# A change to a kernel

A Trainium2 kernel in raw Bass. Each change is traced through the code before it is run; then its result is given, and at the end why.

## The inputs

From the reference program:

~~~python
D_MODEL = 1024
BATCH = 1
SEQ = 1024
DEPTH = 2
DEC_BATCH = 1
DEC_SEQ = 64
PAST_LEN = 512
CHUNK = 64
WIDTH_A = 512
WIDTH_B = 512
MIX_WIDTH = WIDTH_A + WIDTH_B
SSM_GROUP_CH = 16
SSM_GROUPS = WIDTH_A // SSM_GROUP_CH
SSM_STATE = 64
POOL_WINDOWS = (2, 4, 8, 16)
POOL_GROUPS = len(POOL_WINDOWS)
POOL_GROUP_CH = WIDTH_B // POOL_GROUPS
POOL_HIST = max(POOL_WINDOWS) - 1
D_FF = 4 * D_MODEL
RMS_EPS = 1e-5
DT_MIN = 1e-3
DT_MAX = 1e-1
kernel_name = "s5_pool_hybrid_stream_step"
_drawn_inputs = setup_inputs
def setup_inputs(seed: int = 0) -> dict:
    key = jax.random.key(seed)
    ks = jax.random.split(key, 24)
    f32 = jnp.float32
    nrm = lambda k, s, sc: jax.random.normal(k, s, f32) * sc
    n_idx = jnp.arange(SSM_STATE, dtype=f32)
    lam_re = -0.5 + 0.01 * jax.random.normal(ks[5], (DEPTH, SSM_GROUPS, SSM_STATE), f32)
    lam_im = math.pi * n_idx[None, None, :] + 0.01 * jax.random.normal(ks[6], (DEPTH, SSM_GROUPS, SSM_STATE), f32)
    log_dt = jax.random.uniform(ks[7], (DEPTH, SSM_GROUPS), f32, math.log(DT_MIN), math.log(DT_MAX))
    return {
        "x_prompt": nrm(ks[0], (BATCH, SEQ, D_MODEL), 1.0),
        "x_sample": nrm(ks[1], (DEC_BATCH, DEC_SEQ, D_MODEL), 1.0),
        "state_ssm_re": nrm(ks[2], (DEPTH, DEC_BATCH, SSM_GROUPS, SSM_STATE), 0.1),
        "state_ssm_im": nrm(ks[3], (DEPTH, DEC_BATCH, SSM_GROUPS, SSM_STATE), 0.1),
        "state_pool": nrm(ks[4], (DEPTH, DEC_BATCH, POOL_HIST, WIDTH_B), 1.0),
        "g_mix": 1.0 + nrm(ks[8], (DEPTH, D_MODEL), 0.02),
        "g_ffn": 1.0 + nrm(ks[9], (DEPTH, D_MODEL), 0.02),
        "w_in": nrm(ks[10], (DEPTH, D_MODEL, MIX_WIDTH), D_MODEL ** -0.5),
        "ssm_lambda_re": lam_re,
        "ssm_lambda_im": lam_im,
        "ssm_log_dt": log_dt,
        "ssm_b_re": nrm(ks[11], (DEPTH, SSM_GROUPS, SSM_STATE, SSM_GROUP_CH), (2 * SSM_GROUP_CH) ** -0.5),
        "ssm_b_im": nrm(ks[12], (DEPTH, SSM_GROUPS, SSM_STATE, SSM_GROUP_CH), (2 * SSM_GROUP_CH) ** -0.5),
        "ssm_c_re": nrm(ks[13], (DEPTH, SSM_GROUPS, SSM_GROUP_CH, SSM_STATE), (2 * SSM_STATE) ** -0.5),
        "ssm_c_im": nrm(ks[14], (DEPTH, SSM_GROUPS, SSM_GROUP_CH, SSM_STATE), (2 * SSM_STATE) ** -0.5),
        "ssm_d": nrm(ks[15], (DEPTH, WIDTH_A), 1.0),
        "w_glu": nrm(ks[16], (DEPTH, WIDTH_A, WIDTH_A), WIDTH_A ** -0.5),
        "w_pool": nrm(ks[17], (DEPTH, POOL_GROUPS, POOL_GROUP_CH, POOL_GROUP_CH), POOL_GROUP_CH ** -0.5),
        "pool_scale": 1.0 + nrm(ks[18], (DEPTH, WIDTH_B), 0.05),
        "w_out": nrm(ks[19], (DEPTH, MIX_WIDTH, D_MODEL), MIX_WIDTH ** -0.5),
        "w_ff1": nrm(ks[20], (DEPTH, D_MODEL, D_FF), D_MODEL ** -0.5),
        "w_ff2": nrm(ks[21], (DEPTH, D_FF, D_MODEL), D_FF ** -0.5),
        "g_final": 1.0 + nrm(ks[22], (D_MODEL,), 0.02),
    }
def setup_inputs(seed=0):
    import zlib
    import numpy as np
    out = dict(_drawn_inputs(seed))
    spreads = {}
    factors = {'ssm_lambda_re': 3.14, 'ssm_c_re': 3.127, 'ssm_c_im': 3.169, 'g_final': 2.815}
    for name, (base, spread) in spreads.items():
        noise = np.random.default_rng([zlib.crc32(name.encode()), seed]).standard_normal(out[name].shape)
        drawn = base * np.exp(spread * noise) if base else spread * noise
        out[name] = __import__('jax').numpy.asarray(drawn.astype(out[name].dtype))
    for name, factor in factors.items():
        out[name] = (out[name] * factor).astype(out[name].dtype)
    return out
~~~

## The kernel

This version passes the check below. Parts that the changes do not touch are left out, as marked.

~~~python
from contextlib import ExitStack
import numpy as np
import concourse.bass as bass
from concourse import mybir
F32 = mybir.dt.float32
F32R = mybir.dt.float32r
ALU = mybir.AluOpType
ACT = mybir.ActivationFunctionType
P = 128
DM = 1024
LAYERS = 2
SEQ, DSEQ = 1024, 64
BLK = 8
JP, JS = SEQ // BLK, DSEQ // BLK
J = JP + JS
JW = J + 1
T = BLK * J
KD = DM // P
KA = 4
DFF = 4 * DM
GROUPS, CH, ST = 32, 16, 64
GP = GROUPS // 2
EPS = 1e-5
CHUNKS = ((0, 3), (3, 6), (6, 8))
WIDE = 3 * J
B_WIN, B_WOB, B_GLU, B_WOA, B_FF = 0, 8, 12, 14, 18
FFC = DFF // P // KD
NC = 2 * FFC
NB = B_FF + 2 * KD * FFC
T_WIN, T_POOL, T_WOB, T_GLU, T_WOA, T_FF = 0, 8, 12, 20, 24, 32
NT = T_FF + NC * (KA + KD)
NM = 17
C_LRE, C_LIM, C_LDT = 0, 16, 32
C_M = 48
C_BRE = C_M + NM * GP
C_BIM, C_CRE, C_CIM = C_BRE + 256, C_BRE + 512, C_BRE + 768
C_ID = C_BRE + 1024
C_HIST = C_ID + 128
C_RC = C_HIST + 64
NPP = C_RC + 64
L_FFN, L_NEXT, L_SCALE, NLP = 0, 8, 16, 20
D_D, D_INIT, ND = 0, 32, 64
TWO_PI = 6.283185307179586
C1 = 6.28125
# ... lines 45 to 50 stand in the diff
        order.extend(("sum", phase, c) for c in range(3))
    def turns(l, q):
        order.extend(("turn", l, q, ri) for ri in range(2))
    def kernels(l, q):
# ... lines 55 to 68 stand in the diff
        kernels(1, q)
    sums(2)
    for q in range(4):
        drives(1, q)
    sums(3)
    sums(4)
    return {name: n for n, name in enumerate(order)}
def hybrid_trunk(nc, x_in, w_blocks, w_pool, prep_in, gain0, layer_in, dstate_in,
                 y_out, pool_out, ssm_out):
    x_hist = nc.dram_tensor("x_kept", (KD, P, T), F32, kind="Internal").ap()
# ... lines 79 to 82 left out
    cy_dram = nc.dram_tensor("cy_dram", (LAYERS, P, GP, 2, P), F32, kind="Internal").ap()
    k_dram = nc.dram_tensor("k_dram", (LAYERS, CH, GROUPS, 240), F32, kind="Internal").ap()
    SM = small_numbers()
    with ExitStack() as ctx:
# ... lines 87 to 91 left out
        def sem(name):
            return ctx.enter_context(nc.semaphore(name))
# ... lines 94 to 103 left out
        H = KD * T
# ... lines 105 to 108 left out
        cy = at("carry_weights", 2 * H, [P, GP, 2, P])
        kin = at("intra_weights", 2 * H + 4096, [P, GROUPS, P])
# ... lines 111 to 167 left out
        A = R + 6144
        rms = at("rms", A, [P, T])
        late = at("dve_products_late", A, [P, 4, 4 * J])
        tr = at("work_r", A + 1088, [P, T])
        ts = at("work_s", A + 2176, [P, T])
        S = A + 3264
        ones = at("ones", S, [P, P])
# ... lines 175 to 177 left out
        eps_col = at("epsilon", S + 176, [P, 1])
        dd = at("d_and_init", S + 184, [P, ND])
        prep_of = [Prep(l) for l in range(LAYERS)]
        ps = [ctx.enter_context(nc.psum_tensor(f"tile{i}", [P, 3, 512], F32)) for i in range(2)]
# ... lines 182 to 185 left out
        tile_done = sem("tile_done")
        tile_free = sem("tile_free")
        small_done = sem("small_done")
        small_free = sem("small_free")
        carry_done = sem("carry_done")
        carry_free = sem("carry_free")
# ... lines 192 to 198 stand in the diff
        x_kept = sem("x_kept_s")
        rstd = sem("rstd")
# ... lines 201 to 206 stand in the diff
        wp_in = sem("wp_in")
        angles_made = sem("angles_made")
        tables_made = sem("tables_made")
# ... lines 210 to 218 left out
        cy_out = sem("cy_out")
        k_out = sem("k_out")
        zero_set = sem("zero_set")
        k_zero = sem("k_zero")
# ... lines 223 to 225 left out
        hist_out_s = sem("hist_out_s")
        diff_made = sem("diff_made")
        ybh_made = sem("ybh_made")
        x_back = [sem(f"x_back{i}") for i in range(KD)]
        cy_in = sem("cy_in")
        kin_in = sem("kin_in")
        scan_v = sem("scan_v")
        st_v = sem("st_v")
        fin_out = sem("fin_out")
# ... lines 235 to 249 left out
        def halves(tile, flat, also=()):
# ... lines 251 to 271 left out
        def _(sp):
            def fetch(b):
                l, n = divmod(b, NB)
                if b > 1:
                    sp.wait_ge(wlo_made, b - 1)
                cc, n = divmod(n - B_FF, 8)
                if cc < 0 or n < KA:
                    src = w_blocks[b if cc < 0 else l * NB + B_FF + 16 * (cc // 2) + KA * (cc % 2) + n]
                    sp.dma_start(raw[:, b % 2, :], src).then_inc(raw_landed[b % 2], 16)
                else:
                    m = l * NB + B_FF + 16 * (cc // 2) + KD + 2 * (n - KA)
                    cols = slice(512 * (cc % 2), 512 * (cc % 2) + 512)
                    sp.dma_start(raw[:, b % 2, :].rearrange("p (a n) -> p a n", a=2),
                                 w_blocks[m:m + 2, :, cols].rearrange("a p n -> p a n")
                                 ).then_inc(raw_landed[b % 2], 16)
            def store_u(l, q):
                sp.wait_ge(tile_free, l * NT + q + 1 + 2)
                sp.dma_start(ua_dram[q * P:(q + 1) * P].rearrange("a t j -> a (t j)"),
                             (tr, ts)[q % 2][:, :]).then_inc(ua_out, 16)
            def turn_u(l, q):
                sp.wait_ge(ua_out, 16 * (KA * l + q + 1))
                for tau in range(BLK):
                    sp.dma_start(ublk[CH * tau:CH * tau + CH, 8 * q:8 * q + 8, :],
# ... lines 295 to 305 stand in the diff
                for b in range(2, B_FF + 2):
                    if 4 <= b < 8:
                        store_u(l, b - 4)
                    fetch(LB + b)
                    if b == 3:
                        sp.wait_ge(h_made, l * 16 + 8)
                        sp.dma_start(lp[:, :], layer_in[l]).then_inc(lp_in, 16)
                        sp.dma_start(ph[:, :], prep_in[l, :, C_HIST:NPP]).then_inc(ph_in, 16)
                        if l:
                            sp.wait_ge(x_kept, 16 * KD)
# ... lines 316 to 339 stand in the diff
                            sp.dma_start(ya[:, q, :], ya_dram[q * P:(q + 1) * P].rearrange("a t j -> a (t j)")
                                         ).then_inc(ya_in[q], 16)
                for b in range(B_FF + 2, NB + 2):
                    if LB + b < LAYERS * NB:
                        fetch(LB + b)
                    if l == 0 and b == B_FF + 2:
                        sp.wait_ge(zlo_made, KA)
                        sp.wait_ge(st_v, 4)
                        load_prep(1)
                    if l == 0 and b == B_FF + 8 * 6:
                        sp.wait_ge(rot_out, 16)
                        sp.wait_ge(bt_out, 64)
                        sp.wait_ge(cy_out, 256)
                        sp.wait_ge(k_out, 256)
                        sp.dma_start(rot[:, :, :, :, :].rearrange("p h i g j -> p (h i g j)"), rot_dram).then_inc(rot_in, 16)
                        sp.dma_start(bt_all[:, :, :, :], bt_dram).then_inc(bt_in, 16)
        @block.tensor
        def _(pe):
            def products(tile, slot, col, k, xh, xl, first, last):
                for n, (wt, xt) in enumerate(((whi, xh), (whi, xl), (wlo, xh))):
                    lhs = wt[:, slot, col * P:(col + 1) * P]
                    for c, (a, b) in enumerate(CHUNKS):
                        mm = pe.matmul(ps[tile][:, c, 0:(b - a) * J], lhs, xt[:, k, a * J:b * J],
                                       start=(first and n == 0), stop=(last and n == 2))
                return mm
            def product(tile, slot, col0, n_k, xh, xl, ready=None, backwards=False):
                order = list(range(n_k))[::-1] if backwards else list(range(n_k))
                for k in order:
                    if ready:
                        ready(k)
                    mm = products(tile, slot, col0 + k, k, xh, xl, k == order[0], k == order[-1])
                mm.then_inc(tile_done, 1)
            def tile_at(n):
                pe.wait_ge(tile_free, n + 1)
            def block_at(b):
                pe.wait_ge(wlo_made, b + 1)
            def small_at(n):
                pe.wait_ge(small_free, n + 1)
                return sm[n % 2]
# ... lines 379 to 387 stand in the diff
                for ri in range(2):
                    out = small_at(SM["turn", l, q, ri])
                    for g in range(4):
                        mm = pe.transpose(out[:, g * P:(g + 1) * P],
                                          d.xq[:, ri, g, :, :].rearrange("p t c -> p (t c)"),
                                          d.pp[:, C_ID:C_ID + P])
                    mm.then_inc(small_done, 1)
            def kernels(l, q):
                d = prep_of[l]
                pe.wait_ge(y_quart, l * 4 + q + 1)
                for gl in range(2):
                    out = small_at(SM["kernel", l, q, gl])
                    rows = slice(ST * gl, ST * gl + ST)
                    for g in range(4):
                        for ri, b in enumerate((d.bbr, d.bbi)):
                            mm = pe.matmul(out[0:CH, g * P:(g + 1) * P], b[rows, 4 * q + g, :],
                                           d.yq[rows, ri, g, 0:BLK, :].rearrange("p t c -> p (t c)"),
                                           start=(ri == 0), stop=(ri == 1))
                    mm.then_inc(small_done, 1)
            def drives(l, q):
                pe.wait_ge(ublk_in[q], 16 * BLK * (l + 1))
                if l == 0:
                    pe.wait_ge(small_free, SM["turn", 0, q, 1] + 1 + 2)
                elif q == 0:
                    pe.wait_ge(bt_in, 16)
                for g in range(4):
# ... lines 414 to 416 left out
                    for gl in range(2):
                        for ri in range(2):
                            mm = pe.matmul(out[ST * gl:ST * gl + ST, ri * J:(ri + 1) * J],
                                           bt[:, ri, ST * gl:ST * gl + ST],
                                           ublk[:, 2 * (4 * q + g) + gl, :], start=True, stop=True)
                    mm.then_inc(small_done, 1)
            pe.wait_ge(ones_set, 1)
            for l in range(LAYERS):
                LB, LT = l * NB, l * NT
                for t in range(KD):
                    tile_at(LT + t)
                    block_at(LB + t)
# ... lines 429 to 447 stand in the diff
                for i in range(KA):
                    k = KA - 1 - i
                    tile_at(LT + T_POOL + i)
                    pe.wait_ge(diff_made, l * KA + i + 1)
                    for c, (a, b) in enumerate(CHUNKS):
                        out = ps[i % 2][:, c, 0:(b - a) * J].rearrange("p (t j) -> p t j", j=J)
                        pe.matmul(out[:, :, 0:JP], wp[:, k, :], ub[:, k, a:b, 2:2 + JP], start=True, stop=True)
                        mm = pe.matmul(out[:, :, JP:J], wp[:, k, :], ub[:, k, a:b, JP + 4:J + 4],
                                       start=True, stop=True)
                    mm.then_inc(tile_done, 1)
# ... lines 458 to 462 left out
                def wob(n):
                    half_tile(B_WOB, T_WOB, n, ybh, ybl, None if n else
                              lambda k: pe.wait_ge(tile_free, LT + T_POOL + KA - k + 2), True)
                def carry(q):
                    if q == 0:
                        pe.wait_ge(small_free, SM["drive", l, GP - 1] + 1 + 2)
                        if l == 0:
                            pe.wait_ge(small_free, SM["kernel", 0, 3, 1] + 1 + 2)
                        pe.wait_ge(kin_in, 16 * BLK * (l + 1))
                        pe.wait_ge(cy_in, 16 * (l + 1))
                    pe.wait_ge(st_v, l * 4 + q + 1)
                    for u in range(4 * q, 4 * q + 4):
# ... lines 475 to 478 left out
                        for i in range(2):
# ... lines 480 to 483 left out
                            mm = pe.matmul(out, cy[rows, g, 1, :], w[rows, g, 1, 0:J], start=False, stop=True)
                        mm.then_inc(carry_done, 1)
# ... lines 486 to 513 left out
                for cc in range(NC):
# ... lines 515 to 538 left out
                    for m in range(2):
                        products((n + m) % 2, 0, KA * m + KA - 1, KA - 1, ghi, glo, False, True).then_inc(tile_done, 1)
                    for m in range(2, KD):
# ... lines 542 to 545 left out
                        if l == 0 and m == 3 and cc in PREP_CHUNKS:
                            kernels(1, PREP_CHUNKS[cc])
            for c in range(3):
                sum_part(4, c)
        @block.scalar
        def _(act):
            act.sem_inc(small_free, 2)
# ... lines 553 to 555 left out
            def ahead(b, last_tile):
                if b < LAYERS * NB:
                    act.wait_ge(tile_done, last_tile + 1)
# ... lines 559 to 565 stand in the diff
                    act.activation(hhi[:, m, :], x[:, m, :], ACT.Copy, scale=gain[:, m:m + 1]).then_inc(hhi_made, 1)
# ... lines 567 to 572 stand in the diff
                    act.activation(rms[:, a * J:b * J], sm[n % 2][:, 0:(b - a) * J], ACT.Sqrt,
                                   scale=1.0 / DM, bias=eps_col[:, :]).then_inc(small_free, 1)
            def turns(l, q):
                d = prep_of[l]
                if l == 0 and q:
                    act.wait_ge(small_done, SM["drive", 0, 4 * q - 1] + 1)
# ... lines 579 to 583 left out
                for ri in range(2):
                    n = SM["turn", l, q, ri]
                    act.wait_ge(small_done, n + 1)
                    act.activation(d.bt[:, :, ri, :], sm[n % 2][:, :].rearrange("p (g n) -> p g n", n=P),
                                   ACT.Copy).then_inc(small_free, 1)
            def kernels(l, q):
                d = prep_of[l]
                if l * 4 + q:
                    act.wait_ge(k_out, 32 * (l * 4 + q))
                if l == 0 and q == 0:
                    act.wait_ge(ua_out, 16 * KA)
                for gl in range(2):
                    n = SM["kernel", l, q, gl]
                    act.wait_ge(small_done, n + 1)
                    act.activation(d.kst[:, gl, :, :], sm[n % 2][0:CH, :].rearrange("p (g n) -> p g n", n=P),
                                   ACT.Copy).then_inc(small_free, 1)
            def drives(l, q):
                for g in range(4 * q, 4 * q + 4):
                    n = SM["drive", l, g]
                    act.wait_ge(small_done, n + 1)
                    act.activation(w[:, g, :, 0:J], sm[n % 2][:, 0:2 * J].rearrange("p (r j) -> p r j", j=J),
                                   ACT.Copy).then_inc(small_free, 1)
            def exponents(l):
                d = prep_of[l]
                act.wait_ge(pp_in, 16 * (l + 1))
                act.activation(d.q[:, 0, :], d.pp[:, C_LDT:C_LDT + GP], ACT.Exp).then_inc(prep_a, 1)
            def sines(l):
                d = prep_of[l]
                act.wait_ge(angles_made, l + 1)
                act.activation(d.mag[:, :, :], d.mag[:, :, :], ACT.Exp).then_inc(prep_a, 1)
                act.activation(d.s[:, :, :], d.r[:, :, :], ACT.Sin).then_inc(prep_a, 1)
# ... lines 615 to 633 stand in the diff
                LB, LT = l * NB, l * NT
                for t in range(KD):
                    ahead(LB + t + 2, LT + t)
                    if t == 0:
                        roots(2 * l)
                    if l == 0:
                        if 3 <= t < 7:
# ... lines 641 to 648 stand in the diff
                act.dma_start(pool_out[l], hist[:, :, :, :, :].rearrange("p k t n j -> p (k t n j)")
                              ).then_inc(hist_out_s, 16)
                act.wait_ge(lp_in, 16 * (l + 1))
                for i in range(KA):
                    k = KA - 1 - i
                    act.wait_ge(tile_done, LT + T_POOL + i + 1)
                    for pt_, out in halves(ps[i % 2], ybh[:, k, :]):
                        ins = act.activation(out, pt_, ACT.Copy, scale=lp[:, L_SCALE + k:L_SCALE + k + 1])
                    ins.then_inc(ybh_made, 1)
                def wob_ahead(i):
                    ahead(LB + B_WOB + i + 2, LT + T_WOB + 2 * i + 1)
                def carried(q):
# ... lines 661 to 666 left out
                    for tau in range(BLK):
                        act.dma_start(ya_dram[q * P:(q + 1) * P, tau, :].rearrange("(g c) j -> c g j", c=CH),
                                      ublk[CH * tau:CH * tau + CH, 8 * q:8 * q + 8, :]).then_inc(ya_out[q], 16)
# ... lines 670 to 695 left out
                for m in range(KA):
                    act.wait_ge(tile_done, LT + T_GLU + m + 1)
# ... lines 698 to 702 left out
                    act.wait_ge(tile_free, LT + T_GLU + m + 1 + 2)
                    act.activation(yah[:, m, :], ya[:, m, :], ACT.Copy).then_inc(yah_made, 1)
                for m in range(KD):
                    act.wait_ge(tile_free, LT + T_WOA + m + 1 + 2)
# ... lines 707 to 710 left out
                for cc in range(NC):
                    for m in range(KA):
                        n = ff1_tile(l, cc, m)
                        act.wait_ge(tile_free, n + 1 + 2)
                        act.activation(ghi[:, m, :], tr[:, :], ACT.Square).then_inc(ghi_made, 1)
# ... lines 716 to 723 left out
                    for m in range(KD):
                        n = ff2_tile(l, cc, m)
                        if cc == NC - 1:
                            act.wait_ge(tile_free, n + 1 + 2)
# ... lines 728 to 740 left out
            act.wait_ge(hist_out_s, 16 * LAYERS)
            act.wait_ge(fin_out, 16 * LAYERS)
        @block.vector
        def _(v):
            step = Steps(v, dve)
            v.sem_inc(tile_free, 2)
# ... lines 747 to 756 left out
            def low_h(m, n, gain):
                v.wait_ge(hhi_made, n + 1)
                v.scalar_tensor_tensor(hlo[:, m, :], x[:, m, :], gain[:, m:m + 1], f32(hhi[:, m, :]),
# ... lines 760 to 766 stand in the diff
                return ap.unsqueeze(1).broadcast_to([P, n, GP])
            def angles(l):
                d = prep_of[l]
                lre, lim = d.pp[:, C_LRE:C_LRE + GP], d.pp[:, C_LIM:C_LIM + GP]
                ms = d.pp[:, C_M:C_M + NM * GP].rearrange("p (m g) -> p m g", g=GP)
                v.wait_ge(prep_a, l * 4 + 1)
                tt(d.q[:, 1, :], lre, d.q[:, 0, :], ALU.mult)
                tt(d.q[:, 2, :], lim, d.q[:, 0, :], ALU.mult)
                step.wait()
                tt(d.mag[:, :, :], ms, over(d.q[:, 1, :], NM), ALU.mult)
                tt(d.th[:, :, :], ms, over(d.q[:, 2, :], NM), ALU.mult)
                step.wait()
                step(v.tensor_scalar(d.k[:, :, :], d.th[:, :, :], 1.0 / TWO_PI, MAGIC, ALU.mult, ALU.add))
                step.wait()
                step(v.tensor_scalar(d.k[:, :, :], d.k[:, :, :], MAGIC, None, ALU.subtract))
                step.wait()
                step(v.scalar_tensor_tensor(d.r[:, :, :], d.k[:, :, :], -C1, d.th[:, :, :], ALU.mult, ALU.add))
                step.wait()
                step(v.scalar_tensor_tensor(d.r[:, :, :], d.k[:, :, :], -C2, d.r[:, :, :], ALU.mult, ALU.add))
                step.wait()
                step(v.scalar_tensor_tensor(d.r[:, :, :], d.k[:, :, :], -C3, d.r[:, :, :], ALU.mult, ALU.add))
                step.wait()
                v.tensor_scalar(d.r[:, :, :], d.r[:, :, :], 3.1415925, -3.1415925, ALU.min,
                                ALU.max).then_inc(angles_made, 1)
            def discretised(l):
# ... lines 792 to 797 stand in the diff
                step.wait()
                tt(d.pwr[:, :, :], d.mag[:, :, :], d.th[:, :, :], ALU.mult)
                tt(d.pwi[:, :, :], d.mag[:, :, :], d.s[:, :, :], ALU.mult)
                step(v.tensor_copy(rmag[:, :], d.mag[:, NM - 1, :]))
                step(v.tensor_copy(d.phase[:, 0, :], d.th[:, NM - 1, :]))
                step(v.tensor_copy(d.phase[:, 1, :], d.s[:, NM - 1, :]))
# ... lines 804 to 850 left out
            def rotations(l, piece):
# ... lines 852 to 874 left out
            def drive_weights(l, q):
                d = prep_of[l]
                if q:
                    v.wait_ge(small_done, SM["turn", l, q - 1, 1] + 1)
                if l and q == 0:
                    v.wait_ge(rot_out, 16)
                pr, pi = (t[:, 0:BLK, 4 * q:4 * q + 4].rearrange("p m g -> p g m").unsqueeze(3)
                          .broadcast_to([P, 4, BLK, CH]) for t in (d.pwr, d.pwi))
                br, bi = (t[:, 4 * q:4 * q + 4, :].unsqueeze(2).broadcast_to([P, 4, BLK, CH]) for t in (d.bbr, d.bbi))
                t0, t1 = (d.pt[:, i, 0:512].rearrange("p (g m c) -> p g m c", m=BLK, c=CH) for i in range(2))
                step.wait()
                tt(t0, pr, br, ALU.mult)
                tt(t1, pi, bi, ALU.mult)
                step.wait()
                tt(d.xq[:, 0, :, :, :], t0, t1, ALU.subtract)
                step.wait()
                tt(t0, pr, bi, ALU.mult)
                tt(t1, pi, br, ALU.mult)
                step.wait()
                v.tensor_tensor(d.xq[:, 1, :, :, :], t0, t1, ALU.add).then_inc(x_quart, 1)
                v.wait_ge(x_quart, l * 4 + q + 1)
            def carry_weights(l, q):
                d = prep_of[l]
                if q:
                    v.wait_ge(small_done, SM["kernel", l, q - 1, 1] + 1)
                    v.wait_ge(cy_out, 32 * (l * 4 + q))
                cr = d.pp[:, C_CRE:C_CRE + 256].rearrange("p (g c) -> p g c", c=CH)
                ci = d.pp[:, C_CIM:C_CIM + 256].rearrange("p (g c) -> p g c", c=CH)
                pr, pi = (t[:, BLK:2 * BLK + 1, 4 * q:4 * q + 4].rearrange("p m g -> p g m").unsqueeze(3)
                          .broadcast_to([P, 4, BLK + 1, CH]) for t in (d.pwr, d.pwi))
                t0, t1 = (d.pt[:, i, :].rearrange("p (g m c) -> p g m c", m=BLK + 1, c=CH) for i in range(2))
                ab = [[t[:, 4 * q:4 * q + 4, :].unsqueeze(2).broadcast_to([P, 4, BLK + 1, CH]) for t in pair]
                      for pair in ((cr, ci), (d.nci, cr))]
                step.wait()
                tt(t0, pr, ab[0][0], ALU.mult)
                tt(t1, pi, ab[0][1], ALU.mult)
                step.wait()
                tt(d.yq[:, 0, :, :, :], t0, t1, ALU.subtract)
                step.wait()
                tt(t0, pr, ab[1][0], ALU.mult)
                tt(t1, pi, ab[1][1], ALU.mult)
                step.wait()
                v.tensor_tensor(d.yq[:, 1, :, :, :], t0, t1, ALU.subtract).then_inc(y_quart, 1)
                v.wait_ge(y_quart, l * 4 + q + 1)
            def fix_kernel(l, q):
                d = prep_of[l]
                diag = d.diag[:, :].rearrange("p (g c) -> p g c", c=CH)
                eye = d.pp[0:CH, C_ID:C_ID + CH].unsqueeze(1).broadcast_to([CH, 8, CH])
                of = dd[0:CH, D_D + 8 * q:D_D + 8 * q + 8].unsqueeze(2).broadcast_to([CH, 8, CH])
                if q == 0:
                    v.wait_ge(dd_in, 16 * (l + 1))
                step.wait()
                tt(diag, eye, of, ALU.mult)
                step.wait()
                v.wait_ge(small_free, SM["kernel", l, q, 1] + 1 + 2)
                lag0 = d.kst[:, :, :, 0:CH].rearrange("p a g c -> p g a c")
                v.tensor_tensor(lag0, lag0, diag.rearrange("p (g a) c -> p g a c", a=2),
                                ALU.add).then_inc(k_fixed, 1)
# ... lines 933 to 969 left out
            def pre(l, q, tmp=scratch):
                v.wait_ge(small_free, SM["drive", l, 4 * q + 3] + 1 + 2)
                if l and q == 0:
                    v.wait_ge(rot_in, 16)
                if l == 0 and q % 2 == 0:
                    v.wait_ge(rot_made, q // 2 + 1)
                turned(q, -1, 0, tmp)
            def scan(l, q):
                if q == 0:
                    v.wait_ge(dd_in, 16 * (l + 1))
                step.wait()
                for g in range(4 * q, 4 * q + 4):
                    for ri in range(2):
                        step(v.tensor_tensor_scan(w[:, g, ri, 0:JP], rmag[:, g:g + 1].to_broadcast([P, JP]),
                                                  w[:, g, ri, 0:JP], 0.0, ALU.mult, ALU.add))
                        step(v.tensor_tensor_scan(w[:, g, ri, JP:J], rmag[:, g:g + 1].to_broadcast([P, JS]),
                                                  w[:, g, ri, JP:J], dd[:, D_INIT + ri * GP + g:D_INIT + ri * GP + g + 1],
                                                  ALU.mult, ALU.add))
            def post(l, q, tmp=late):
# ... lines 989 to 991 left out
                for s, j in enumerate((JP, J)):
# ... lines 993 to 997 left out
                v.wait_ge(st_v, l * 4 + q + 1)
                step.wait()
# ... lines 1000 to 1020 stand in the diff
                    v.wait_ge(tile_done, LT + t + 1)
                    if t >= 2:
                        v.wait_ge(ua_out, 16 * (KA * l + t - 1))
                    for pt_, out, r in halves(ps[t % 2], (tr, ts)[t % 2][:, :], (rms[:, :],)):
                        ins = v.tensor_tensor(out, pt_, r, ALU.mult)
                    ins.then_inc(tile_free, 1)
                    split_lo(LB + t + 2)
                def win_b(t):
                    k = KD - 1 - t
                    v.wait_ge(tile_done, LT + t + 1)
                    if l == 0 and t == KD - 1:
                        v.wait_ge(small_done, SM["turn", 0, 3, 1] + 1)
                    step(v.memset(ub[:, k, :, 0:2], 0.0))
                    if t == KA:
                        v.wait_ge(ph_in, 16 * (l + 1))
                    step(v.tensor_copy(ub[:, k, :, JP + 2:JP + 4],
                                       ph[:, 16 * k:16 * k + 16].rearrange("p (t j) -> p t j", j=2)))
                    for ch, (a, b) in (((0, 2), (0, 6)), ((2, 3), (6, 8))):
                        nt = (b - a) // (ch[1] - ch[0])
                        src = ps[t % 2][:, ch[0]:ch[1], 0:nt * J].rearrange("p c (t j) -> p c t j", j=J)
                        r = rms[:, a * J:b * J].rearrange("p (c t j) -> p c t j", t=nt, j=J)
                        dst = ub[:, k, a:b, :].rearrange("p (c t) j -> p c t j", t=nt)
                        for f, g in ((slice(0, JP), slice(2, JP + 2)), (slice(JP, J), slice(JP + 4, J + 4))):
                            ins = v.tensor_tensor(dst[:, :, :, g], src[:, :, :, f], r[:, :, :, f], ALU.mult)
                    ins.then_inc(tile_free, 1)
                    v.wait_ge(tile_free, LT + t + 1 + 2)
                    for n, e in ((0, JP), (1, J + 2)):
                        ins = v.tensor_copy(hist[:, k, :, n, :], ub[:, k, :, e:e + 2])
                    ins.then_inc(hist_made, 1)
                    split_lo(LB + t + 2)
                def y_b(i):
# ... lines 1052 to 1056 left out
                    ins.then_inc(tile_free, 1)
                def add_to_x(n, m):
                    v.wait_ge(tile_done, n + 1)
                    for pt_, xt in halves(ps[n % 2], x[:, m, :]):
                        ins = v.tensor_tensor(xt, pt_, xt, ALU.add)
                    ins.then_inc(tile_free, 1)
                def wob(m):
                    v.wait_ge(x_back[m], 16 * (l + 1))
                    add_to_x(LT + T_WOB + m, m)
                    if m % 2 and m < 7:
                        split_lo(LB + B_WOB + m // 2 + 2)
# ... lines 1068 to 1074 stand in the diff
                    drive_weights(0, 0)
                    win_a(2)
# ... lines 1077 to 1106 stand in the diff
                    pre(0, 2, late)
                    scan(0, 2)
                    wob(1)
                    post(0, 2)
                    wob(2)
                    pre(0, 3, late)
                    scan(0, 3)
# ... lines 1114 to 1154 left out
                for m in range(KA):
                    v.wait_ge(sig_made, l * KA + m + 1)
                    v.tensor_tensor(ya[:, m, :], ya[:, m, :], (tr, ts)[m % 2][:, :], ALU.mult).then_inc(tile_free, 1)
# ... lines 1158 to 1167 left out
                for cc in range(NC):
                    for m in range(KA):
                        n = ff1_tile(l, cc, m)
                        v.wait_ge(tile_done, n + 1)
                        for pt_, out, r in halves(ps[n % 2], tr[:, :], (rms[:, :],)):
                            ins = v.scalar_tensor_tensor(out, pt_, 0.0, r, ALU.max, ALU.mult)
                        ins.then_inc(tile_free, 1)
                        v.wait_ge(tile_free, n + 1 + 2)
                        v.tensor_tensor(ts[:, :], tr[:, :], tr[:, :], ALU.mult).then_inc(sq_v, 1)
# ... lines 1177 to 1180 left out
                        v.tensor_tensor(glo[:, m, :], ts[:, :], f32(ghi[:, m, :]), ALU.subtract).then_inc(hid_made, 1)
# ... lines 1182 to 1193 left out
                    for m in range(KD):
# ... lines 1195 to 1198 left out
                        if l == 0 and m == 6 and cc in PREP_CHUNKS:
                            fix_kernel(1, PREP_CHUNKS[cc])
# ... lines 1201 to 1203 left out
            for m in range(KD):
                v.scalar_tensor_tensor(x[:, m, :], x[:, m, :], lp[:, L_NEXT + m:L_NEXT + m + 1], rms[:, :],
                                       ALU.mult, ALU.mult).then_inc(y_made, 1)
        @block.gpsimd
# ... lines 1208 to 1221 stand in the diff
                pool.dma_start(rot_dram, prep_of[1].rot[:, :, :, :, :].rearrange("p h i g j -> p (h i g j)")
                               ).then_inc(rot_out, 16)
            def drive_weights_out(q):
                pool.wait_ge(small_free, SM["turn", 1, q, 1] + 1 + 2)
                pool.dma_start(bt_dram[:, 4 * q:4 * q + 4, :, :], prep_of[1].bt[:, :, :, :]).then_inc(bt_out, 16)
            def carry_weights_out(l, q):
                pool.wait_ge(y_quart, l * 4 + q + 1)
                for ri in range(2):
                    pool.dma_start(cy_dram[l, :, 4 * q:4 * q + 4, ri, :],
                                   prep_of[l].yq[:, ri, :, 1:BLK + 1, :].rearrange("p g m c -> p g (m c)")
                                   ).then_inc(cy_out, 16)
            def kernels_out(l, q):
                pool.wait_ge(k_fixed, l * 4 + q + 1)
# ... lines 1235 to 1240 stand in the diff
            pool.wait_ge(zero_set, 1)
# ... lines 1242 to 1254 stand in the diff
                drive_weights_out(q)
# ... lines 1256 to 1262 stand in the diff
    d = xp.shape[-1]
    a = np.concatenate([xp.reshape(JP, BLK, d), xs.reshape(JS, BLK, d)], axis=0)
    return np.ascontiguousarray(a.transpose(2, 1, 0)).reshape(d // P, P, T)
# ... lines 1266 to 1269 left out
def kernel(**inputs):
# ... lines 1271 to 1274 left out
    x_in = _frames(a["x_prompt"][0], a["x_sample"][0])
# ... lines 1276 to 1332 left out
~~~

## The check

Each version is built for the chip and then run in the instruction-level simulator with its race detector on. The run must end, and the outputs must be finite and agree with the reference within bounds. A version can fail by a data race, a semaphore race, a deadlock, NaN or inf, wrong values, a read of memory that it has not written, or a refusal by the build. The simulator fills memory that was never written with NaN and refuses most reads of bytes that still belong to an earlier tile.

## Change 1, to the kernel above

~~~diff
--- before.py
+++ after.py
@@ -45,6 +45,7 @@
 C2 = 0.00193500518798828125
 C3 = TWO_PI - C1 - C2
 MAGIC = 12582912.0
+KERNEL_AFTER = {3: 0, 4: 1, 6: 2, 7: 3}
 def small_numbers():
     order = []
     def sums(phase):
@@ -55,14 +56,13 @@
         order.extend(("kernel", l, q, gl) for gl in range(2))
     def drives(l, q):
         order.extend(("drive", l, 4 * q + g) for g in range(4))
-    sums(0)
     for t in range(2, 8):
         if 3 <= t < 7:
             drives(0, t - 3)
         if t < 6:
             turns(0, t - 2)
-        if t >= 4:
-            kernels(0, t - 4)
+        if t in KERNEL_AFTER:
+            kernels(0, KERNEL_AFTER[t])
     sums(1)
     for q in range(4):
         turns(1, q)
@@ -192,7 +192,8 @@
         const_in = sem("const_in")
         x_in_s = [sem(f"x_in{i}") for i in range(KD)]
         sq_made = sem("sq_made")
-        first_sq = sem("first_sq")
+        sq_summed = sem("sq_summed")
+        roots_made = sem("roots_made")
         sq_added = sem("sq_added")
         hhi_made = sem("hhi_made")
         h_made = sem("h_made")
@@ -201,6 +202,7 @@
         ones_set = sem("ones_set")
         dve = sem("dve_step")
         pp_in = sem("pp_in")
+        bc_in = sem("bc_in")
         dd_in = sem("dd_in")
         lp_in = sem("lp_in")
         ph_in = sem("ph_in")
@@ -295,11 +297,12 @@
                                  ua_dram[q * P:(q + 1) * P, tau, :].rearrange("(g c) j -> c g j", c=CH)
                                  ).then_inc(ublk_in[q], 16)
             def load_prep(l):
-                sp.dma_start(prep_of[l].pp[:, :], prep_in[l, :, 0:C_HIST]).then_inc(pp_in, 16)
+                sp.dma_start(prep_of[l].pp[:, 0:C_BRE], prep_in[l, :, 0:C_BRE]).then_inc(pp_in, 16)
+                sp.dma_start(prep_of[l].pp[:, C_BRE:], prep_in[l, :, C_BRE:C_HIST]).then_inc(bc_in, 16)
                 sp.dma_start(dd[:, :], dstate_in[l]).then_inc(dd_in, 16)
             sp.dma_start(g0[:, :], gain0).then_inc(const_in, 16)
+            load_prep(0)
             fetch(0)
-            load_prep(0)
             fetch(1)
             for l in range(LAYERS):
                 LB, LT = l * NB, l * NT
@@ -316,24 +319,6 @@
                         sp.dma_start(wp[:, :, :].rearrange("p k d -> p (k d)"), w_pool[l]).then_inc(wp_in, 16)
                     if 4 <= b < 8:
                         turn_u(l, b - 4)
-                    if b == B_WOB + 2:
-                        sp.wait_ge(tile_done, LT + KD)
-                        sp.wait_ge(cy_out, 128 * (l + 1))
-                        sp.dma_start(cy[:, :, :, :], cy_dram[l]).then_inc(cy_in, 16)
-                        sp.wait_ge(k_out, 128 * (l + 1))
-                        sp.wait_ge(k_zero, 32)
-                        for tau in range(BLK):
-                            a = CH * (BLK - 1 - tau)
-                            sp.dma_start(kin[CH * tau:CH * tau + CH, :, :],
-                                         k_dram[l, :, :, a:a + P]).then_inc(kin_in, 16)
-                        sp.wait_ge(tile_free, LT + T_POOL + KA + 2)
-                        for m in range(6):
-                            sp.dma_start(x[:, m, :], (x_in, x_hist)[l][m]).then_inc(x_back[m], 16)
-                    if b == B_WOB + 3:
-                        sp.wait_ge(hist_out_s, 16 * (l + 1))
-                        sp.wait_ge(fin_out, 16 * (l + 1))
-                        for m in range(6, KD):
-                            sp.dma_start(x[:, m, :], (x_in, x_hist)[l][m]).then_inc(x_back[m], 16)
                     if b == B_GLU + 1:
                         for q in range(4):
                             sp.wait_ge(ya_out[q], 16 * BLK * (l + 1))
@@ -379,9 +364,15 @@
             def sum_part(phase, c):
                 a, b = CHUNKS[c]
                 out = small_at(SM["sum", phase, c])
-                pe.wait_ge(sq_added, 7 * phase + 7)
+                pe.wait_ge(sq_added, 7 * phase)
                 pe.matmul(out[:, 0:(b - a) * J], ones[:, :], rms[:, a * J:b * J],
                           start=True, stop=True).then_inc(small_done, 1)
+            def summed(m):
+                pe.wait_ge(sq_made, m + 1)
+                for c, (a, b) in enumerate(CHUNKS):
+                    mm = pe.matmul(ps[1][:, c, 0:(b - a) * J], ones[:, :], (rms, tr, ts)[m % 3][:, a * J:b * J],
+                                   start=(m == 0), stop=(m == KD - 1))
+                mm.then_inc(sq_summed, 1)
             def turns(l, q):
                 d = prep_of[l]
                 pe.wait_ge(x_quart, l * 4 + q + 1)
@@ -429,19 +420,24 @@
                     def ready(k):
                         if t == 0:
                             pe.wait_ge(h_made, l * 16 + k + 1)
-                        if t == 1 and k == 1:
-                            sum_part(2 * l, 0)
-                            sum_part(2 * l, 1)
-                        if t == 1 and k == 4:
-                            sum_part(2 * l, 2)
+                        if l and t == 1 and k == 1:
+                            sum_part(2, 0)
+                            sum_part(2, 1)
+                        if l and t == 1 and k == 4:
+                            sum_part(2, 2)
+                        if l == 0 and t == 0 and k:
+                            summed(k - 1)
+                    if l == 0 and t == 1:
+                        summed(KD - 1)
+                        pe.wait_ge(roots_made, 3)
                     product(t % 2, t % 2, 0, KD, hhi, hlo, ready)
                     if l == 0:
                         if 3 <= t < 7:
                             drives(0, t - 3)
                         if 2 <= t < 6:
                             turns(0, t - 2)
-                        if t >= 4:
-                            kernels(0, t - 4)
+                        if t in KERNEL_AFTER:
+                            kernels(0, KERNEL_AFTER[t])
                     elif 2 <= t < 6:
                         drives(1, t - 2)
                 pe.wait_ge(wp_in, 16 * (l + 1))
@@ -559,7 +555,7 @@
                     split_hi(b)
             def finish(m, phase, gain, keep):
                 if m > 2:
-                    act.wait_ge(sq_added, 7 * phase + m - 2)
+                    act.wait_ge(sq_added, 7 * (phase - 1) + m - 2)
                 dst = (tr, ts)[m % 2] if m else rms
                 act.activation(dst[:, :], x[:, m, :], ACT.Square).then_inc(sq_made, 1)
                 if gain is not None:
@@ -567,6 +563,12 @@
                 if keep is not None:
                     act.dma_start(keep, x[:, m, :]).then_inc(x_kept, 16)
             def roots(phase):
+                if phase == 0:
+                    act.wait_ge(sq_summed, KD)
+                    for c, (a, b) in enumerate(CHUNKS):
+                        act.activation(rms[:, a * J:b * J], ps[1][:, c, 0:(b - a) * J], ACT.Sqrt,
+                                       scale=1.0 / DM, bias=eps_col[:, :]).then_inc(roots_made, 1)
+                    return
                 for c, (a, b) in enumerate(CHUNKS):
                     n = SM["sum", phase, c]
                     act.wait_ge(small_done, n + 1)
@@ -615,19 +617,17 @@
                 act.activation(d.k[:, :, :], d.r[:, :, :], ACT.Sin, scale=0.5).then_inc(prep_a, 1)
             for m in range(KD):
                 act.dma_start(x[:, m, :], x_in[m]).then_inc(x_in_s[m], 16)
+            exponents(0)
             split_hi(0)
             act.wait_ge(const_in, 16)
             for m in range(KD):
                 act.wait_ge(x_in_s[m], 16)
-                if m % 2 == 0:
-                    if m > 2:
-                        act.wait_ge(sq_added, m - 2)
-                    act.activation((tr if m else rms)[:, :], x[:, m, :], ACT.Square).then_inc(sq_made, 1)
                 act.activation(hhi[:, m, :], x[:, m, :], ACT.Copy, scale=g0[:, m:m + 1]).then_inc(hhi_made, 1)
-                if m == 1:
-                    exponents(0)
-                if m == 3:
+                if m == 0:
                     sines(0)
+                if m > 2:
+                    act.wait_ge(sq_summed, m - 2)
+                act.activation((rms, tr, ts)[m % 3][:, :], x[:, m, :], ACT.Square).then_inc(sq_made, 1)
             split_hi(1)
             act.wait_ge(ones_set, 1)
             for l in range(LAYERS):
@@ -641,8 +641,8 @@
                             drives(0, t - 3)
                         if 2 <= t < 6:
                             turns(0, t - 2)
-                        if t >= 4:
-                            kernels(0, t - 4)
+                        if t in KERNEL_AFTER:
+                            kernels(0, KERNEL_AFTER[t])
                     elif 2 <= t < 6:
                         drives(1, t - 2)
                 act.wait_ge(hist_made, l * KA + KA)
@@ -760,7 +760,10 @@
                                        ALU.mult, ALU.subtract).then_inc(h_made, 1)
             def inverse(phase):
                 for c, (a, b) in enumerate(CHUNKS):
-                    v.wait_ge(small_free, SM["sum", phase, c] + 1 + 2)
+                    if phase:
+                        v.wait_ge(small_free, SM["sum", phase, c] + 1 + 2)
+                    else:
+                        v.wait_ge(roots_made, c + 1)
                     v.reciprocal(rms[:, a * J:b * J], rms[:, a * J:b * J]).then_inc(rstd, 1)
                 v.wait_ge(rstd, 3 * phase + 3)
             def over(ap, n):
@@ -792,6 +795,7 @@
                 d = prep_of[l]
                 lre, lim = d.pp[:, C_LRE:C_LRE + GP], d.pp[:, C_LIM:C_LIM + GP]
                 v.wait_ge(prep_a, l * 4 + 4)
+                v.wait_ge(bc_in, 16 * (l + 1))
                 tt(d.th[:, :, :], d.k[:, :, :], d.k[:, :, :], ALU.mult)
                 step.wait()
                 step(v.tensor_scalar(d.th[:, :, :], d.th[:, :, :], -2.0, 1.0, ALU.mult, ALU.add))
@@ -1000,21 +1004,17 @@
             v.memset(eps_col[:, :], EPS)
             v.memset(ones[:, :], 1.0).then_inc(ones_set, 1)
             v.memset(zero[:, :], 0.0).then_inc(zero_set, 1)
+            angles(0)
             split_lo(0)
             v.wait_ge(const_in, 16)
             for m in range(KD):
                 v.wait_ge(x_in_s[m], 16)
-                if m % 2:
-                    if m > 2:
-                        v.wait_ge(sq_added, m - 2)
-                    v.tensor_tensor(ts[:, :], x[:, m, :], x[:, m, :], ALU.mult).then_inc(first_sq, 1)
                 low_h(m, m, g0)
-                if m == 1:
-                    angles(0)
-                if m == 4:
+                if m == 3:
                     discretised(0)
             split_lo(1)
             rotations(0, 0)
+            rotations(0, 1)
             for l in range(LAYERS):
                 LB, LT = l * NB, l * NT
                 def win_a(t):
@@ -1068,7 +1068,6 @@
                 if l == 0:
                     inverse(0)
                     win_a(0)
-                    rotations(0, 1)
                     rotations(0, 2)
                     win_a(1)
                     rotations(0, 3)
@@ -1077,30 +1076,30 @@
                     drive_weights(0, 1)
                     carry_weights(0, 0)
                     win_a(3)
+                    drive_weights(0, 2)
+                    carry_weights(0, 1)
+                    fix_kernel(0, 0)
+                    win_b(4)
                     pre(0, 0)
-                    drive_weights(0, 2)
                     scan(0, 0)
-                    win_b(4)
                     drive_weights(0, 3)
-                    carry_weights(0, 1)
+                    win_b(5)
+                    carry_weights(0, 2)
+                    fix_kernel(0, 1)
                     pooled(0, 3)
-                    win_b(5)
-                    fix_kernel(0, 0)
-                    carry_weights(0, 2)
+                    win_b(6)
+                    carry_weights(0, 3)
                     pooled(0, 2)
-                    pre(0, 1)
-                    win_b(6)
-                    fix_kernel(0, 1)
-                    carry_weights(0, 3)
+                    fix_kernel(0, 2)
+                    win_b(7)
                     pooled(0, 1)
-                    scan(0, 1)
-                    win_b(7)
-                    fix_kernel(0, 2)
                     pooled(0, 0)
                     v.wait_ge(lp_in, 16)
                     for i in range(KA):
                         y_b(i)
                     fix_kernel(0, 3)
+                    pre(0, 1, late)
+                    scan(0, 1)
                     post(0, 0)
                     post(0, 1)
                     wob(0)
@@ -1208,14 +1207,9 @@
         def _(pool):
             def add_squares(phase):
                 for m in range(1, KD):
-                    if phase == 0:
-                        pool.wait_ge(sq_made, m // 2 + 1)
-                        if m % 2:
-                            pool.wait_ge(first_sq, (m + 1) // 2)
-                    else:
-                        pool.wait_ge(sq_made, 8 * phase - 4 + m + 1)
+                    pool.wait_ge(sq_made, 8 * phase + m + 1)
                     if m > 1:
-                        pool.wait_ge(sq_added, 7 * phase + m - 1)
+                        pool.wait_ge(sq_added, 7 * (phase - 1) + m - 1)
                     pool.tensor_tensor(rms[:, :], rms[:, :], (tr, ts)[m % 2][:, :], ALU.add).then_inc(sq_added, 1)
             def rotations_out():
                 pool.wait_ge(rot_made, 4)
@@ -1235,6 +1229,26 @@
                 for gl in range(2):
                     pool.dma_start(k_dram[l, :, 8 * q + gl:8 * q + 8:2, 112:240],
                                    prep_of[l].kst[:, gl, :, :]).then_inc(k_out, 16)
+            def x_back_in(l, first, last):
+                for m in range(first, last):
+                    pool.dma_start(x[:, m, :], (x_in, x_hist)[l][m]).then_inc(x_back[m], 16)
+            def carry_in(l):
+                pool.wait_ge(tile_done, l * NT + KD)
+                pool.wait_ge(cy_out, 128 * (l + 1))
+                pool.dma_start(cy[:, :, :, :], cy_dram[l]).then_inc(cy_in, 16)
+                pool.wait_ge(k_out, 128 * (l + 1))
+                pool.wait_ge(k_zero, 32)
+                for tau in range(BLK):
+                    a = CH * (BLK - 1 - tau)
+                    pool.dma_start(kin[CH * tau:CH * tau + CH, :, :],
+                                   k_dram[l, :, :, a:a + P]).then_inc(kin_in, 16)
+            def x_first_back(l):
+                pool.wait_ge(tile_free, l * NT + T_POOL + KA + 2)
+                x_back_in(l, 0, 6)
+            def x_last_back(l):
+                pool.wait_ge(hist_out_s, 16 * (l + 1))
+                pool.wait_ge(fin_out, 16 * (l + 1))
+                x_back_in(l, 6, KD)
             def states_out(l):
                 pool.wait_ge(st_v, l * 4 + 4)
                 pool.dma_start(ssm_out[l], fin[:, :, :, :].rearrange("p s r g -> p (s r g)")).then_inc(fin_out, 16)
@@ -1242,13 +1256,13 @@
             for l in range(LAYERS):
                 pool.dma_start(k_dram[l, :, :, 0:112], zero[:, :].unsqueeze(1).broadcast_to([CH, GROUPS, 112])
                                ).then_inc(k_zero, 16)
-            add_squares(0)
             for q in range(4):
                 carry_weights_out(0, q)
-                if q:
-                    kernels_out(0, q - 1)
-            kernels_out(0, 3)
+                kernels_out(0, q)
+            carry_in(0)
+            x_first_back(0)
             states_out(0)
+            x_last_back(0)
             add_squares(1)
             rotations_out()
             for q in range(4):
@@ -1256,7 +1270,10 @@
                 carry_weights_out(1, q)
                 kernels_out(1, q)
             add_squares(2)
+            carry_in(1)
+            x_first_back(1)
             states_out(1)
+            x_last_back(1)
             add_squares(3)
             add_squares(4)
 def _frames(xp, xs):
~~~

### Trace

1. The diff in order.
- `KERNEL_AFTER` puts intra-kernel matmuls after t = 3, 4, 6, 7, and `sums(0)` leaves the small-slot numbering.
- Semaphores: `first_sq` goes; `sq_summed`, `roots_made`, `bc_in` arrive.
- SP: `load_prep` is split in two and issued before `fetch(0)`. The blocks loading `cy`, `kin` and `x` leave.
- PE: `sum_part` threshold becomes 7*phase, and `summed(m)` accumulates squares in `ps[1]`.
- ACT: phase offsets change, `roots(0)` reads `ps[1]`, squares rotate over rms/tr/ts, and `exponents`/`sines` move.
- DVE: `inverse(0)` waits on `roots_made`, `discretised` waits on `bc_in`, and layer 0 is reordered, with `pre(0, 1, late)` moved.
- Pool: `add_squares(0)` goes; `carry_in`, `x_first_back` and `x_last_back` arrive.

2. Small numbers. Per t, the list holds: t=2 turns(0); t=3 drives(0), turns(1), kernels(0); t=4 drives(1), turns(2), kernels(1); t=5 drives(2), turns(3); t=6 drives(3), kernels(2); t=7 kernels(3). The PE and ACT bodies use the same tests in the same order. Slots and waits come from `SM`, so the shift by three stays consistent.

3. Can the square buffers be overwritten early? Square m goes to `(rms, tr, ts)[m % 3]`. For m=3, ACT waits `sq_summed` 1, so `summed(0)` has read rms. For m=7 it waits 5, so `summed(4)` has read tr. PE waits `sq_made` m+1. `summed(0)` runs in `ready(1)` of tile 0 and `summed(6)` in `ready(7)`; `summed(7)` follows the tile. Closed.

4. Does that form a cycle? ACT square 3 needs `summed(0)`, which needs `h_made` 2, hence `hhi_made` 2 and `low_h(1)`. ACT issued both hhi copies earlier. For m=7, `summed(4)` needs `h_made` 6, hence hhi 5, issued before square 5. PE needs `wlo_made` 1, from `split_lo(0)` after `angles(0)`; that needs `prep_a` 1, from `exponents(0)`, now before `split_hi(0)`. `sines(0)` needs `angles_made` 1, and `discretised(0)` at m=3 needs `prep_a` 4. No cycle.

5. PSUM. `summed` writes three banks of `ps[1]`, start only at m=0 and stop at m=7, while tile 0 uses `ps[0]`. These are different banks, so the accumulation bits of the groups stay apart, as the Trainium skill's PSUM page describes. ACT reads `ps[1]` after `sq_summed` 8, and PE waits `roots_made` 3 before product 1. The roots write rms after all eight sums have read. `win_a(0)` writes tr only after `inverse(0)`, so summed(7)'s read of tr is ordered. `ones` is fp32 like the squares, set under `ones_set`; eps precedes it.

6. Later phase counts. Phase 0 gives `sq_made` exactly 8. Phase 1, m=1 waits 10, meaning squares 0 and 1. Its seven adds end at `sq_added` 7, matching `7 * phase`. `finish` at m=3 waits 1 in phase 1 and 22 in phase 4, while m=7 there waits 26. The final phase reaches 28.

7. Prep split. `angles` reads columns 0..C_BRE-1 (LRE, LIM and C_M), covered by `pp_in` through `prep_a` 1. B, C and the identity are in the second DMA. `discretised` waits `bc_in` 16*(l+1) before the drive and carry weights; `x_quart` and `y_quart` carry that to PE. The two slices add up to the former full transfer.

8. Could `kernels(0,0)` at t=3 hang ACT on `ua_out` 64? Store 3 needs `tile_free` 6, from `win_a(3)`, which needs tile 3 and `ua_out` 32. DVE runs `drive_weights(0,1)` and `carry_weights(0,0)` before it; neither needs ACT's t=3 kernel copy. SP's `fetch(6)` needs `wlo_made` 5, from `win_a(2)`. Store 3 therefore lands. Each `turn_u` waits for its store's full count before the next store, so no partial increments mix.

9. The DVE/Pool chain. `carry_weights(0,1)` needs `cy_out` 32, available before any kernel store. `fix_kernel(0,0)` then lets Pool issue `kernels_out(0,0)` and carry 1. `carry_weights(0,2)` wants `cy_out` 64, after that fix. `fix_kernel(0,1)` needs ACT t=4 with `k_out` 32, also satisfied. `carry_weights(0,3)` wants 96, after fix 1. `fix_kernel(0,2)` needs PE t=6, `y_quart` 3 and `k_out` 64. `fix_kernel(0,3)` needs `k_out` 96. Each is produced earlier. `x_quart` 3 precedes win_b(4) and `x_quart` 4 precedes win_b(5), so turns progress.

10. Does `pre(0, 1, late)` destroy live data? `late` has 16*136 = 2176 words, covering rms and tr. The last rms read is win_b(7), earlier on DVE. Store 2 from tr finished before ACT's `ua_out` 64, which precedes `fix_kernel(0,3)`'s `small_free` wait. Previously `post(0,0)` wrote `late` straight after that same fix, so no kst transfer becomes newly exposed. `scratch` is left out; `pre(0,0)` now lies inside the span in which the former `pre(0,0)` and `pre(0,1)` used it.

11. Moved reloads. `carry_in` keeps tile, `cy_out`, `k_out` and `k_zero` waits. `x_first_back(0)` needs y_b and all fixes, which precede wob(0). `states_out` precedes `x_last_back`, so `fin_out` is reachable. For layer 1, is x_hist written before Pool reads it? SP waits `x_kept` before loading wp; PE waits `wp_in` before the pool tiles; their `tile_free` reaches Pool. The order holds. Every increment of `cy_in`, `kin_in` and `x_back` now comes from Pool.

12. Which SP orders vanished with the block? `load_prep(1)` formerly followed `fin_out` and `cy_out`. Now `ya_out` follows PE's carry, hence `cy_in` and `cy_out`; `zlo_made` follows wob(7), hence `x_back` and `fin_out`. Raw slots keep their `wlo_made` guard.

13. Left out are the Prep layout, `rotations` temporaries and `pooled`; nothing printed shows an overlap from moving `rotations(0,1)`. The riskiest new access is the accumulation in `ps[1]`, closed by `pe.wait_ge(roots_made, 3)`. The forecast is a clean run.

Verdict before the run: it passes the check (chance of passing: 82 in 100).

### Result

The version passed the check.

## Why change 1 passed

A near version failed with a semaphore race:

~~~text
SemaphoreRace: Activation (I-13727) waits for semaphore $129 pp_in >= 16, which can be met by SP (I-134) (incremented it to 16) and also by SP (I-135) (incremented it to 32): on hardware the wait may pass after either.
~~~

From that version to this one:

~~~diff
--- before.py
+++ after.py
@@ -203,4 +203,5 @@
         dve = sem("dve_step")
         pp_in = sem("pp_in")
+        bc_in = sem("bc_in")
         dd_in = sem("dd_in")
         lp_in = sem("lp_in")
@@ -298,5 +299,5 @@
             def load_prep(l):
                 sp.dma_start(prep_of[l].pp[:, 0:C_BRE], prep_in[l, :, 0:C_BRE]).then_inc(pp_in, 16)
-                sp.dma_start(prep_of[l].pp[:, C_BRE:], prep_in[l, :, C_BRE:C_HIST]).then_inc(pp_in, 16)
+                sp.dma_start(prep_of[l].pp[:, C_BRE:], prep_in[l, :, C_BRE:C_HIST]).then_inc(bc_in, 16)
                 sp.dma_start(dd[:, :], dstate_in[l]).then_inc(dd_in, 16)
             sp.dma_start(g0[:, :], gain0).then_inc(const_in, 16)
@@ -607,5 +608,5 @@
             def exponents(l):
                 d = prep_of[l]
-                act.wait_ge(pp_in, 32 * l + (32 if l else 16))
+                act.wait_ge(pp_in, 16 * (l + 1))
                 act.activation(d.q[:, 0, :], d.pp[:, C_LDT:C_LDT + GP], ACT.Exp).then_inc(prep_a, 1)
             def sines(l):
@@ -795,5 +796,5 @@
                 lre, lim = d.pp[:, C_LRE:C_LRE + GP], d.pp[:, C_LIM:C_LIM + GP]
                 v.wait_ge(prep_a, l * 4 + 4)
-                v.wait_ge(pp_in, 32 * (l + 1))
+                v.wait_ge(bc_in, 16 * (l + 1))
                 tt(d.th[:, :, :], d.k[:, :, :], d.k[:, :, :], ALU.mult)
                 step.wait()
~~~

The easiest place to break is the split of the prep load. `load_prep` now starts two transfers back to back on SP with no wait between them. `exponents(0)` is meant to start on the first alone, which holds the `C_LDT` columns it reads.

The passing code gives each transfer its own count. The first ends in `.then_inc(pp_in, 16)` and is met by `act.wait_ge(pp_in, 16 * (l + 1))`. The second ends in `.then_inc(bc_in, 16)` and is met by `v.wait_ge(bc_in, 16 * (l + 1))` in `discretised`, ahead of the B, C and identity users.

In the near version both raised `pp_in`, and `exponents(0)` waited for 16 out of a possible 32. The message names SP I-134 (to 16) and I-135 (to 32) as either able to meet Activation I-13727. The message shows the fault: the wait can be met by either increment, and the second is ordered neither after the wait nor after the first. The Trainium skill's DMA page gives the mechanism: a DMA's count arrives in parts, so a later transfer's parts can fill an earlier one's 16. The chip case is not run.

The moved sum of squares also holds. `act.wait_ge(sq_summed, m - 2)` protects the three rotating buffers, and `pe.wait_ge(roots_made, 3)` protects `ps[1]` before product 1.

The trace in hindsight. The forecast was right. Steps 3 to 5 close the rotating squares and `ps[1]`, and step 7 closes the prep split. Step 7 follows both waits to their readers but does not ask whether one count could be filled by two transfers, which is the near version's fault.

Step 2 is false in "the shift by three stays consistent". In layer 0 `kernel(0,0,0)` moves from 17 to 8, a drop of nine, and `turn(0,2,0)` moves from 15 to 14, a drop of one. Three holds for the entries up to `turn(0,1,1)` and again from `drive(0,12)` on; between them the drops are one and nine. The PE and ACT orders still match.

The `scratch` part of step 10 and the `zlo_made` claim of step 12 rest on left-out lines. The simulator's pass settles those doubts for the checker only.

To carry over. When one load is split so that a consumer can start on the first part, check that the two DMAs in flight raise different semaphores, or that every wait asks for their full total.
